# A change to a kernel

A Trainium2 kernel in Tile. Each change is traced through the code before it is run; then its result is given, and at the end why.

## The inputs

From the reference program:

~~~python
D_MODEL = 1024
BATCH = 1
SEQ = 256
DEPTH = 2
ATTN_HEADS = 16
HEAD_DIM = 64
ATTN_WIDTH = ATTN_HEADS * HEAD_DIM
IDX_HEADS = 8
IDX_DIM = 64
IDX_SCALE = (IDX_HEADS ** -0.5) * (IDX_DIM ** -0.5)
TOPK_MAX = 256
Q_BLOCK = 128
ROPE_THETA = 10000.0
D_INNER = 2 * D_MODEL
SSM_HEAD_DIM = 64
SSM_HEADS = D_INNER // SSM_HEAD_DIM
SSM_GROUPS = 4
HEADS_PER_GROUP = SSM_HEADS // SSM_GROUPS
D_STATE = 128
SSM_CONV = 4
SSM_CHUNK = 256
XBC_WIDTH = D_INNER + 2 * SSM_GROUPS * D_STATE
D_FF = 2816
FFN_CONV = 3
EPS = 1e-6
SPLITS = (ATTN_WIDTH, ATTN_WIDTH, ATTN_WIDTH, IDX_HEADS * IDX_DIM, IDX_DIM, IDX_HEADS,
          D_INNER, XBC_WIDTH, SSM_HEADS, D_MODEL, D_MODEL)
IN_WIDTH = sum(SPLITS)
SPLIT_POINTS = tuple(int(v) for v in np.cumsum(SPLITS)[:-1])
DEPTH_2 = 1
N_HEADS = D_MODEL // HEAD_DIM
N_MOBA = N_HEADS // 4
N_FOX = (N_HEADS - N_MOBA) // 2
N_DIL = N_HEADS - N_MOBA - N_FOX
N_ALIBI = N_MOBA + N_DIL
MOBA_BLOCK = 256
MOBA_TOPK = 3
MOBA_QCHUNK = 32
def setup_inputs(seed=0):
    out = dict(first_inputs(seed))
    for name, value in second_inputs(seed + 1).items():
        if name != "x":
            out[name + "_2"] = value
    return out
def setup_inputs(seed=0):
    import zlib
    import numpy as np
    out = dict(_drawn_inputs(seed))
    spreads = {}
    factors = {'q_norm_g': 7.449,
     'k_norm_g': 7.283,
     'ssm_conv_b': 8.0,
     'd_skip': 3.242,
     'ffn_conv_b': 8.0,
     'attn_norm_2': 2.978,
     'q_gain_2': 6.313,
     'k_gain_2': 6.254,
     'out_gain_2': 4.468,
     'mlp_norm_2': 3.542}
    for name, (base, spread) in spreads.items():
        noise = np.random.default_rng([zlib.crc32(name.encode()), seed]).standard_normal(out[name].shape)
        drawn = base * np.exp(spread * noise) if base else spread * noise
        out[name] = __import__('jax').numpy.asarray(drawn.astype(out[name].dtype))
    for name, factor in factors.items():
        out[name] = (out[name] * factor).astype(out[name].dtype)
    return out
~~~

## The kernel

This version passes the check below. Parts that the changes do not touch are left out, as marked.

~~~python
from contextlib import ExitStack
import numpy as np
import concourse.bass as bass
import concourse.tile as tile
from concourse import mybir
from concourse._compat import with_exitstack
F32 = mybir.dt.float32
F32R = mybir.dt.float32r
I32 = mybir.dt.int32
AF = mybir.ActivationFunctionType
OP = mybir.AluOpType
AX = mybir.AxisListType
P = 128
T = 256
TS = T + 2
D = 1024
KD = 8
HEADS = 16
HD = 64
IDX_HEADS = 8
IDX_SCALE = (8 ** -0.5) * (64 ** -0.5)
N_KEEP = 64
# ... lines 23 to 29 stand in the diff
SPAN = ((0, P), (P, T))
N_DIL = 6
N_MOBA = 4
# ... lines 33 to 40 left out
PCW = _o
@with_exitstack
def block_stack(ctx: ExitStack, tc: tile.TileContext, A, out, dbg=None):
    nc = tc.nc
    pool = ctx.enter_context(tc.tile_pool(name="sb", bufs=1))
    psum = ctx.enter_context(tc.tile_pool(name="ps", bufs=1, space=bass.MemoryType.PSUM))
# ... lines 47 to 59 stand in the diff
            nc.gpsimd.dma_start(dbg[name], ap)
# ... lines 61 to 67 stand in the diff
    ones = kc[:, 256:384]
    inv_freq = kc[:, 640:672]
    onehot = kc[0:64, 672:704]
    par = [sb([P, PCW], f"par{l}") for l in range(2)]
    par2 = sb([P, 24], "par2")
    rows = sb([P, 390], "rows")
    onehotr = sb([64, 32], "onehotr", F32R)
# ... lines 75 to 90 left out
        S.activation(a, a, AF.Exp, scale=-1.0)
        V.tensor_scalar(z, a, 2.0, None, op0=OP.add)
        V.reciprocal(z, z)
        V.tensor_tensor(z, a, z, op=OP.mult)
        V.tensor_tensor(a, z, z, op=OP.mult)
# ... lines 96 to 98 left out
        V.scalar_tensor_tensor(q, q, 1.0, z, op0=OP.add, op1=OP.mult)
# ... lines 100 to 120 left out
        V.tensor_scalar(half, ang, 0.5, None, op0=OP.mult)
        V.tensor_tensor(x2, half, half, op=OP.mult)
# ... lines 123 to 130 left out
        V.scalar_tensor_tensor(ps_, ps_, 1.0, half, op0=OP.add, op1=OP.mult)
# ... lines 132 to 136 left out
        V.scalar_tensor_tensor(sin, pc_, 1.0, ps_, op0=OP.add, op1=OP.mult)
        V.tensor_scalar(sin, sin, 2.0, None, op0=OP.mult)
        V.tensor_tensor(cos, ps_, ps_, op=OP.mult)
# ... lines 140 to 142 left out
        trig.update(cos=cos, sin=sin)
    def rope_tables(g, scale, tag):
# ... lines 145 to 147 left out
        for t in range(2):
# ... lines 149 to 153 left out
            else:
                V.scalar_tensor_tensor(ct[:, t, 0:32], cos[:, t], scale, g[:, 0:32], op0=OP.mult, op1=OP.mult)
                V.scalar_tensor_tensor(ct[:, t, 32:64], cos[:, t], scale, g[:, 32:64], op0=OP.mult, op1=OP.mult)
                V.scalar_tensor_tensor(st[:, t, 0:32], sin[:, t], -scale, g[:, 32:64], op0=OP.mult, op1=OP.mult)
# ... lines 158 to 181 stand in the diff
    def cm(ws, n_tiles, kt_n, xh, xl, evac):
# ... lines 183 to 210 stand in the diff
                    k = hf * 4 + j
                    w = slice(j * width, (j + 1) * width)
                    TE.matmul(acc[:, t], xh(k)[:, tk], wh[:, w], start=k == 0 and t == 0, stop=False)
                    TE.matmul(acc[:, t], xl(k)[:, tk], wh[:, w], start=False, stop=False)
                    TE.matmul(acc[:, t], xh(k)[:, tk], wl[:, w], start=False, stop=k == 7 and t == 1)
            if hf == 1:
                evac(acc)
# ... lines 218 to 250 stand in the diff
        dense = list(dense)
        n = sum(d[1] for d in dense)
        done = at = 0
        for g, _ in dense:
            for _ in g:
                done += 1
                while at < len(side) and at * n < done * len(side):
                    side[at]()
                    at += 1
                background()
        while at < len(side):
            side[at]()
            at += 1
    def some(g, n):
        for _ in range(n):
            next(g)
            background()
    def run(g, items=()):
        items, n = list(items), 0
        for _ in g:
            n += 1
            background()
            while items and items[0][0] <= n:
                items.pop(0)[1]()
        for i in items:
            i[1]()
    ada_work = []
    tick = {"n": 0.0, "per": 1.0}
    def pace(per):
        tick.update(n=0.0, per=per)
    later = []
    def defer(steps, f):
        later.append([steps, f])
    def background():
# ... lines 285 to 289 left out
        if ada_work and tick["n"] >= tick["per"]:
            tick["n"] -= tick["per"]
            ada_work.pop(0)()
    mods = [sb([P, 48], f"mod{l}") for l in range(2)]
    gains = [sb([P, 16], f"gain{l}") for l in range(2)]
    def pcol(l, name):
        a, b = PC[name]
        return par[l][:, a:b]
    def ada_steps(l, tags=None):
# ... lines 299 to 311 stand in the diff
                    V.scalar_tensor_tensor(gain[:, i:i + 1], mod[:, 8 + i:9 + i], 1.0, pcol(l, "norm1_g")[:, i:i + 1],
                                           op0=OP.add, op1=OP.mult)
                    return
                s = slice(2 * i, 2 * i + 2)
                V.tensor_tensor(mod[:, s], mod[:, s], par[l][:, s], op=OP.add)
                if 16 <= i < 20:
                    c = 2 * i - 32
                    V.scalar_tensor_tensor(gain[:, 8 + c:10 + c], mod[:, s], 1.0, pcol(l, "norm2_g")[:, c:c + 2],
# ... lines 320 to 322 left out
    class Norm:
        def __init__(self, n, inv_n, keep=False, then=None, lag=1):
            self.n, self.inv_n, self.seen, self.keep, self.then, self.lag = n, inv_n, 0, keep, then, lag
        def add(self, x):
            self.seen += 1
            sq = sb([P, T], "nacc" if self.seen == 1 else "t1k", bufs=2 if self.seen == 1 else 9)
# ... lines 329 to 351 stand in the diff
        def spread(self):
            pb = ps_sd()
            for t in range(2):
                TE.matmul(pb[:, t * P:(t + 1) * P], bc(self.tok[:, t:t + 1], [P, P]), ident, start=True, stop=True)
            self.rows = pb[:, 0:T]
            if self.keep:
                self.rows = sb([P, T], "nrows")
                S.copy(self.rows, pb[:, 0:T])
# ... lines 360 to 366 stand in the diff
            self.l = sb([P, KD, T], "H1", F32R)
        def add(self, k, rows, gain, shift):
            a = sb([P, T], "t1k", bufs=9)
            V.scalar_tensor_tensor(a, xT[:, k], gain[:, k:k + 1], rows, op0=OP.mult, op1=OP.mult)
            if shift is None:
                split_act(a, self.h[:, k], self.l[:, k])
                return
            S.activation(self.h[:, k], a, AF.Identity, bias=shift[:, k:k + 1])
            V.scalar_tensor_tensor(self.l[:, k], a, shift[:, k:k + 1], self.h[:, k].bitcast(F32),
                                   op0=OP.add, op1=OP.subtract)
        def all(self, rows, gain, shift):
            for k in range(KD):
                self.add(k, rows, gain, shift)
        def parts(self):
# ... lines 381 to 385 left out
        def add(self, k, gain, shift):
            h, l = self.h[:, k], self.l[:, k]
            S.activation(h[:, 0:T], xT[:, k], AF.Copy, scale=gain[:, k:k + 1])
            V.scalar_tensor_tensor(l[:, 0:T], xT[:, k], gain[:, k:k + 1], h[:, 0:T].bitcast(F32),
                                   op0=OP.mult, op1=OP.subtract)
            if shift is not None:
                c = bc(shift[:, k:k + 1], [P, 2])
                V.tensor_copy(h[:, T:TS], c)
                V.tensor_tensor(l[:, T:TS], c, h[:, T:TS].bitcast(F32), op=OP.subtract)
    def behind(norm, shifted, ev, n):
        def f(acc):
            u = sb([P, T], "t1k", bufs=9)
            V.tensor_tensor(u, acc[:, 0:T], norm.rows, op=OP.mult)
            if shifted:
                b = sb([P, 1], "sft", bufs=4)
                V.tensor_copy(b, acc[:, T:T + 1])
                S.activation(u, u, AF.Identity, bias=b)
            ev(n, u)
        return f
    def transpose_heads(src, dst, n_pairs):
        def f():
            pt = ps_sd()
            for j in range(n_pairs):
                for t in range(2):
                    TE.transpose(pt[:, j * T + t * P: j * T + (t + 1) * P], src[:, t, j * P:(j + 1) * P], ident)
            for j in range(n_pairs):
                S.copy(dst(j), pt[:, j * T:(j + 1) * T])
        defer(4, f)
    def rope(acc, nh, ct, st, res):
        a4 = acc.rearrange("p t (h d) -> p t h d", d=HD)
        w = nh * HD
        t1 = res.rearrange("p t (h d) -> p t h d", d=HD)
        t2 = sb([P, 2, 256], "rp2", bufs=2)[:, :, 0:w].rearrange("p t (h d) -> p t h d", d=HD)
        def tab(x, lo, hi):
            return bc(x[:, :, lo:hi].unsqueeze(2), [P, 2, nh, hi - lo])
        V.tensor_tensor(t1, a4, tab(ct, 0, 64), op=OP.mult)
        V.tensor_tensor(t2[:, :, :, 0:32], a4[:, :, :, 32:64], tab(st, 0, 32), op=OP.mult)
# ... lines 423 to 437 stand in the diff
            V.tensor_tensor(y.rearrange("p (t h) -> p t h", t=2), y.rearrange("p (t h) -> p t h", t=2),
                            bc(tok.unsqueeze(2), [P, 2, nh]), op=OP.mult)
        return y
    def by_head(dst, src, r, nh):
        V.tensor_tensor(dst.rearrange("p t (h d) -> p t h d", d=HD),
                        src.rearrange("p t (h d) -> p t h d", d=HD),
                        bc(r.rearrange("p (t h) -> p t h", t=2).unsqueeze(3), [P, 2, nh, HD]), op=OP.mult)
    def softmax_steps(p, qt, kt, v, logits, o_evac):
        st = {}
        def scores():
            pr = sb([P, 2, 384], "P0", bufs=2)
            nm = sb([P, 4], "nm", bufs=3)
# ... lines 450 to 497 left out
    def first_layer(l, norm, scaled):
        ws = Stream(A[f"w{l}"])
        mod, gain = mods[l], gains[l]
        rw = rows[:, l * 192:(l + 1) * 192]
        g1h = sb([P, 8], "g1h")
        nd = Normed()
        hh, hl = nd.parts()
        oa = None
        def ev_ga(n, acc):
            nonlocal oa
            if oa is None:
                oa = sb([P, KD, T], "O")
# ... lines 510 to 521 stand in the diff
        else:
            g = first(ws, [("c", P, TS)] * 4, *scaled.parts(),
                      [behind(norm, True, ev_ga, n) for n in range(4)])
            some(g, 4)
            nd.all(norm.rows, gain[:, 0:8], mod[:, 0:8])
            run(g)
        wide["on"] = False
        cwh = sb([P, 24, 4], "cwh")
        cbh = sb([P, 24], "cbh")
# ... lines 531 to 535 left out
        qk = [sb([P, T], f"Q{i}") for i in range(16)]
# ... lines 537 to 543 left out
        def ev_iq(i):
            def f(acc):
                r = sb([P, 2, 256], "rp1", bufs=3)
                rope(acc, 4, ic, is_, r)
# ... lines 548 to 553 stand in the diff
            transpose_heads(r, lambda p: ikt, 1)
            V.tensor_scalar(iw, acc[:, :, 64:72], IDX_SCALE, None, op0=OP.mult)
            V.tensor_tensor(dtu, acc[:, :, 72:104], bc(rw[:, 0:32].unsqueeze(1), [P, 2, 32]), op=OP.add)
        qr = [None] * 4
        def ev_q(i):
            def f(acc):
                qr[i] = head_rstd(acc, 4)
                x = sb([P, 2, 256], "rp1", bufs=3)
                rope(acc, 4, qc, qs_, x)
                transpose_heads(x, lambda p: qk[2 * i + p], 2)
            return f
        def ev_k(i):
            def f(acc):
                r = head_rstd(acc, 4)
                x = sb([P, 2, 256], "rp1", bufs=3)
                rope(acc, 4, kc_, ks_, x)
                by_head(x, x, r, 4)
                transpose_heads(x, lambda p: qk[8 + 2 * i + p], 2)
            return f
        def ev_v(i):
# ... lines 574 to 586 stand in the diff
                r = slice(h % 2 * HD, (h % 2 + 1) * HD)
                sc = ps_sd()
                TE.matmul(sc[:, 0:P], iqt[r, h // 2, 0:P], ikt[r, 0:P], start=True, stop=True)
                TE.matmul(sc[:, P:384], iqt[r, h // 2, P:T], ikt[r, 0:T], start=True, stop=True)
                rl = sb([P, 384], "rp2", bufs=2)
                S.activation(rl, sc[:, 0:384], AF.Relu)
                for t in range(2):
                    o, w = SPAN[t]
                    prev = cneg[:, T - w:T] if h == 0 else work[t]
# ... lines 596 to 612 stand in the diff
            ath[p] = sb([P, T], f"Q{p}", F32R)
            atl[p] = sb([P, T], f"Q{8 + p}", F32R)
            split_act(po, ath[p], atl[p])
        def logits(p, t, j, sc, dst, nm, sm):
            o, w = SPAN[t]
            h4 = 2 * p % 4 + j
# ... lines 619 to 626 stand in the diff
            ch = n + 16 if n < 8 else n - 8
            dst = bcm[:, n] if n < 8 else xs[ch // 8][:, ch % 8]
            c = sb([P, T], "t1k", bufs=9)
            S.activation(c, acc, AF.Identity, scale=cwh[:, ch, 3:4], bias=cbh[:, ch:ch + 1])
# ... lines 631 to 633 left out
            th = sb([P, T], "t1k", bufs=9)
# ... lines 635 to 637 left out
            th = sb([P, T], "t1k", bufs=9)
# ... lines 639 to 642 left out
        weave([(group(i), 6) for i in range(1, 4)] + [(cm(ws, 24, 8, hh, hl, ev_xbc), 24)], side)
# ... lines 644 to 648 left out
        core = {}
        def steps_dt():
# ... lines 651 to 654 left out
            ae = sb([P, 32], "ae")
            S.activation(ae, rw[:, 32:64], AF.Exp)
            a2 = sb([P, 2, 2, 32], "a2")
# ... lines 658 to 663 stand in the diff
            csf = sb([64, T], "csf")
            S.copy(csf, pc[0:64, 0:T])
# ... lines 666 to 677 stand in the diff
                TE.matmul(pcb[:, 0:T], bcm[:, g, 0:P], bcm[:, 4 + g], start=True, stop=True)
                TE.matmul(pcb[:, T:384], bcm[:, g, P:T], bcm[:, 4 + g, P:T], start=True, stop=True)
# ... lines 680 to 683 left out
                for t in range(2):
                    px = ps_sd()
# ... lines 686 to 688 left out
                    V.tensor_tensor(xd[:, t].rearrange("p (h d) -> p h d", d=HD),
                                    px.rearrange("p (h d) -> p h d", d=HD),
                                    bc(core["dt"][:, t, 8 * g:8 * g + 8].unsqueeze(2), [P, 8, HD]), op=OP.mult)
                core.update(cb=cb, xd=xd)
            return f
        def pair(c):
            w = {}
            def weights():
                pd = ps_sd()
# ... lines 698 to 705 stand in the diff
                V.tensor_tensor(e, e, bc(core["cb"].unsqueeze(1), [P, 2, 384]), op=OP.mult)
                w["w"], w["xd"] = e, core["xd"]
            def product():
                py = ps_sd()
                for j in range(2):
                    h = 2 * c + j
                    r = slice(j * HD, (j + 1) * HD)
                    hc = slice((h % 8) * HD, (h % 8 + 1) * HD)
# ... lines 714 to 718 left out
        def group_items(g):
            a, b = zip(*[pair(c) for c in range(4 * g, 4 * g + 4)])
            return [group_start(g), a[0], a[1], b[0], a[2], b[1], a[3], b[2], b[3]]
        def group_end(g):
            def then(rows):
                if g % 2 == 0:
                    yl.append(sb([P, KD, T], ("B2", "B3")[g // 2], F32R))
                for c in range(4 * g, 4 * g + 4):
                    x = xs[c // 8][:, c % 8]
                    V.scalar_tensor_tensor(x, x, gs[:, c:c + 1], rows, op0=OP.mult, op1=OP.mult)
# ... lines 729 to 735 stand in the diff
        gs = sb([P, 16], "gs")
        V.tensor_scalar(gs, pcol(l, "ssm_g"), 0.5, None, op0=OP.mult)
        tg = {}
        def ev_gate(n, acc):
            th = sb([P, T], "tg", bufs=3)
            S.activation(th, acc, AF.Tanh, scale=0.5)
# ... lines 742 to 755 stand in the diff
            show("oa", oa[:, 0]), show("y0", xs[0][:, 0]), show("dt", core["dt"]), show("ncs", core["ncs"])
        mh = sb([P, KD, T], "S0", F32R)
        ml = sb([P, KD, T], "S1", F32R)
        def ev_os(i):
            def f(n, acc):
                k = 2 * i + n
                b = sb([P, T], "t1k", bufs=9)
                V.scalar_tensor_tensor(b, tg[n], 1.0, acc, op0=OP.add, op1=OP.mult)
# ... lines 764 to 780 stand in the diff
        if l == 0:
            show("x_mid", xT)
        nd = Normed()
        hh, hl = nd.parts()
        fwh = sb([P, 22, 3], "fwh")
        fbh = sb([P, 22], "fbh")
# ... lines 787 to 791 left out
        def ev_up(n, acc):
# ... lines 793 to 795 left out
            c = sb([P, T], "t1k", bufs=9)
# ... lines 797 to 803 left out
            th = sb([P, T], "t1k", bufs=9)
# ... lines 805 to 807 left out
            split_act(th, ph[i], pl[i])
        pace(1e9)
        g = first(ws, [("c", P, TS)] * 4, *sc.parts(), [behind(norm, True, ev_up, n) for n in range(4)])
        some(g, 4)
        nd.all(norm.rows, gain[:, 8:16], mod[:, 24:32])
        ph = hi_tiles(22, ("M",))
# ... lines 814 to 820 stand in the diff
            norm2.add(xT[:, n])
            if l == 0:
# ... lines 823 to 829 stand in the diff
    def second_layer(norm, sc):
        tabs = sb([P, 3, T], "cact")
        nc.sync.dma_start(tabs, A["tables"])
        dist, dist_dil, mult_dil = tabs[:, 0], tabs[:, 1], tabs[:, 2]
        ws = Stream(A["w2"])
        nd = Normed()
        hh, hl = nd.parts()
        qk = [sb([P, T], f"Q{i}") for i in range(16)]
# ... lines 838 to 843 left out
            def f(acc):
                r = head_rstd(acc, 4, late and late.tok)
                x = sb([P, 2, 256], "rp1", bufs=3)
                V.tensor_tensor(x, acc, bc(gains[:, which, i * 256:(i + 1) * 256].unsqueeze(1), [P, 2, 256]),
                                op=OP.mult)
                by_head(x, x, r, 4)
                transpose_heads(x, lambda p: qk[8 * which + 2 * i + p], 2)
            return f
        def ev_v(i, late=None):
            def f(acc):
                dst = v[:, :, i * 256:(i + 1) * 256]
                if late is None:
                    S.copy(dst, acc)
                    return
                for t in range(2):
                    S.activation(dst[:, t], acc[:, t], AF.Copy, scale=late.tok[:, t:t + 1])
            return f
        g = first(ws, [("t", 256)] * 3, *sc.parts(), [ev_qk(0, 0, norm), ev_qk(0, 1, norm), ev_v(0, norm)])
        some(g, 8)
        nd.all(norm.rows, par2[:, 0:8], None)
        run(g)
        gf = sb([P, 3, T], "O")
        def ev_g(n, acc):
# ... lines 867 to 874 stand in the diff
                w = slice(6 * k, 6 * k + 6)
                TE.matmul(acc, wh[:, w], hh(k), start=k == 0, stop=False)
                TE.matmul(acc, wh[:, w], hl(k), start=False, stop=False)
                TE.matmul(acc, wl[:, w], hh(k), start=False, stop=k == 7)
            ft = sb([6, T], "t1k", bufs=9)
            S.copy(ft, acc)
            gate["ft"] = ft
        def forget_log():
# ... lines 883 to 894 left out
        def forget_sums():
# ... lines 896 to 899 left out
            cum = sb([32, T], "csf")
            S.copy(cum, pc[0:32, 0:T])
            gate["cum"] = cum
        def forget_tables():
# ... lines 904 to 915 left out
        def o_evac(p, po):
            S.copy(y[:, p], po)
        def logits(p):
            def f(p, t, j, sc, dst, nm, sm):
# ... lines 920 to 936 left out
                else:
                    S.activation(dst, dst, AF.Exp, bias=nm)
                    V.scalar_tensor_tensor(dst, dst, 1.0, mult_dil[:, lo:T], op0=OP.mult, op1=OP.mult,
                                           accum_out=sm)
# ... lines 941 to 945 left out
        yl = [None] * KD
        def group_norm(a, b):
            def then(rows):
                for k in range(a, b):
                    V.scalar_tensor_tensor(y[:, k], y[:, k], og[:, k:k + 1], rows, op0=OP.mult, op1=OP.mult)
                    if a == 2:
                        V.scalar_tensor_tensor(y[:, k], gf[:, k - 2], 1.0, y[:, k], op0=OP.add, op1=OP.mult)
                    yh[k] = sb([P, T], f"Q{k}", F32R)
# ... lines 954 to 960 stand in the diff
        def group_steps():
            for i, evs in ((1, (0, 1)), (2, (0, 1)), (1, (2,)), (3, (0, 1)), (2, (2,)), (3, (2,))):
                for e in evs:
# ... lines 964 to 977 stand in the diff
            norm.add(xT[:, n])
            sc.add(n, par2[:, 16:24], None)
        wide["on"] = True
        run(first(ws, [("c", P, T)] * 4, lambda k: yh[k], lambda k: yl[k],
                  [lambda acc, n=n: ev_out(n, acc[:, 0:T]) for n in range(4)]))
        run(cm(ws, 4, 8, lambda k: yh[k], lambda k: yl[k], lambda n, acc: ev_out(n + 4, acc)))
        show("x2", xT)
        nd = Normed()
        hh, hl = nd.parts()
        ph = pl = None
        def ev_up(n, acc):
            r = sb([P, T], "t1k", bufs=9)
# ... lines 990 to 994 left out
        nd.all(norm.rows, par2[:, 16:24], None)
        ph = hi_tiles(32, ("S0", "S1"))
        pl = lo_tiles(32, ("B2", "B3", "M", "O"))
        run(g)
        run(cm(ws, 28, 8, hh, hl, lambda n, acc: ev_up(n + 4, acc)))
        def ev_down(n, acc):
            V.tensor_tensor(xT[:, n], acc, xT[:, n], op=OP.add)
# ... lines 1002 to 1010 stand in the diff
def _cm(w, tiles=None):
    k, n = w.shape
    b = w.reshape(k // P, P, n // P, P).transpose(1, 2, 0, 3)
    if tiles is not None:
        b = b[:, tiles]
    return b.reshape(P, -1)
def _first(ws):
    return _tm(np.concatenate(ws, axis=1))
def _tm(w):
    return w.reshape(KD, P, -1).transpose(1, 0, 2).reshape(P, -1)
def _cols(v):
    return v.reshape(-1, P).T
# ... lines 1023 to 1033 stand in the diff
    up = i["w_up"][l]
    parts += [_first([i["w_out"][l][:, 128 * n:128 * n + 128] for n in range(4)]), _cm(i["w_out"][l], [4, 5, 6, 7]), _first([up[:, 128 * n:128 * n + 128] for n in (0, 22, 1, 23)]),
              _cm(up, [t for n in range(2, 22) for t in (n, 22 + n)]), _cm(i["w_down"][l])]
    return np.concatenate(parts, axis=1)
def _pack_second(i):
    w = i["w_in_2"][0]
    parts = [_first([w[:, c:c + 256] for c in (0, 1024, 2048)]), _tm(w[:, 3072:3078])]
    parts += [_tm(w[:, 1024 * c + 256 * j:1024 * c + 256 * j + 256])
# ... lines 1042 to 1045 left out
    return np.concatenate(parts, axis=1)
# ... lines 1047 to 1065 left out
def _layout(i):
# ... lines 1067 to 1072 left out
    rows = []
# ... lines 1074 to 1103 left out
~~~

## The check

Each version is built for the chip and then run in the instruction-level simulator with its race detector on. The run must end, and the outputs must be finite and agree with the reference within bounds. A version can fail by a data race, a semaphore race, a deadlock, NaN or inf, wrong values, a read of memory that it has not written, or a refusal by the build. The simulator fills memory that was never written with NaN and refuses most reads of bytes that still belong to an earlier tile. Tile gives a tile its slot at its first write; tiles of one tag take their slots in the order in which the code first writes them, while other ready work may be reordered; a deadlock over slots is found when the kernel is built.

## Change 1, to the kernel above

~~~diff
--- before.py
+++ after.py
@@ -23,7 +23,7 @@
 SSM_HEADS = 32
 D_FF = 2816
 EPS = 1e-6
-RAW = 3
+RAW = 10
 WB = 4
 NEG = -1e30
 TAKEN = -3e38
@@ -47,13 +47,13 @@
     def sb(shape, tag, dtype=F32, bufs=1):
         return pool.tile(list(shape), dtype, tag=tag, name=tag, bufs=bufs)
     def ps_mm():
-        return psum.tile([P, 512], F32, tag="mm", name="mm", bufs=4)
+        return psum.tile([P, 512], F32, tag="mm", name="mm", bufs=5)
     wide = {"on": False, "n": 0}
     def ps_acc():
         wide["n"] += 1
         return ps_sd() if wide["on"] and wide["n"] % 2 else ps_mm()
     def ps_sd():
-        return psum.tile([P, 512], F32, tag="sd", name="sd", bufs=4)
+        return psum.tile([P, 512], F32, tag="sd", name="sd", bufs=3)
     V, S, G, TE = nc.vector, nc.scalar, nc.gpsimd, nc.tensor
     def show(name, ap):
         if dbg is not None and name in dbg:
@@ -61,7 +61,6 @@
     def bc(ap, shape):
         return ap.broadcast_to(list(shape))
     kc = sb([P, 704], "kc")
-    nc.sync.dma_start(kc, A["consts"])
     ident = kc[:, 0:128]
     tri_ones = kc[:, 128:384]
     cneg = kc[:, 384:640]
@@ -158,24 +157,22 @@
                 V.scalar_tensor_tensor(st[:, t, 32:64], sin[:, t], scale, g[:, 0:32], op0=OP.mult, op1=OP.mult)
         return ct, st
     cact = sb([P, 1024], "cact")
-    ctmp = sb([P, 2, 1024], "raw", bufs=RAW)[:, 0]
+    ctmp = sb([P, 1024], "raw", bufs=RAW)
     nc.sync.dma_start(cact, A["c"].partition_broadcast(P))
     S.activation(ctmp, cact, AF.Tanh, scale=0.5)
     V.scalar_tensor_tensor(cact, ctmp, 1.0, cact, op0=OP.add, op1=OP.mult)
     class Stream:
         def __init__(self, ap):
             self.ap, self.at = ap, 0
-        def load(self, n):
-            raw = sb([P, 2048], "raw", bufs=RAW)
-            nc.sync.dma_start(raw[:, 0:n], self.ap[:, self.at:self.at + n])
+        def split(self, n):
+            raw = sb([P, 1024], "raw", bufs=RAW)[:, 0:n]
+            nc.sync.dma_start(raw, self.ap[:, self.at:self.at + n])
             self.at += n
-            return raw
-    def split(raw, n):
-        wh = sb([P, 1024], "wh", F32R, WB)
-        wl = sb([P, 1024], "wl", F32R, WB)
-        S.copy(wh[:, 0:n], raw)
-        V.tensor_tensor(wl[:, 0:n], raw, wh[:, 0:n].bitcast(F32), op=OP.subtract)
-        return wh, wl
+            wh = sb([P, 1024], "wh", F32R, WB)[:, 0:n]
+            wl = raw.bitcast(F32R)
+            S.copy(wh, raw)
+            V.tensor_tensor(wl, raw, wh.bitcast(F32), op=OP.subtract)
+            return wh, wl
     def split_act(src, hi, lo):
         S.copy(hi, src)
         V.tensor_tensor(lo, src, hi.bitcast(F32), op=OP.subtract)
@@ -183,28 +180,24 @@
         total, at = n_tiles * kt_n, 0
         acc = None
         while at < total:
-            nb = min(16, total - at)
-            raw = ws.load(nb * 128)
-            for h0 in range(0, nb, 8):
-                hb = min(8, nb - h0)
-                wh, wl = split(raw[:, h0 * 128:(h0 + hb) * 128], hb * 128)
-                for b in range(hb):
-                    n, k = divmod(at, kt_n)
-                    if k == 0:
-                        acc = ps_acc()[:, 0:T]
-                    w = slice(b * 128, b * 128 + 128)
-                    TE.matmul(acc, wh[:, w], xh(k), start=k == 0, stop=False)
-                    TE.matmul(acc, wh[:, w], xl(k), start=False, stop=False)
-                    TE.matmul(acc, wl[:, w], xh(k), start=False, stop=k == kt_n - 1)
-                    if k == kt_n - 1:
-                        evac(n, acc)
-                    at += 1
-                yield
+            nb = min(8, total - at)
+            wh, wl = ws.split(nb * 128)
+            for b in range(nb):
+                n, k = divmod(at, kt_n)
+                if k == 0:
+                    acc = ps_acc()[:, 0:T]
+                w = slice(b * 128, b * 128 + 128)
+                TE.matmul(acc, wh[:, w], xh(k), start=k == 0, stop=False)
+                TE.matmul(acc, wh[:, w], xl(k), start=False, stop=False)
+                TE.matmul(acc, wl[:, w], xh(k), start=False, stop=k == kt_n - 1)
+                if k == kt_n - 1:
+                    evac(n, acc)
+                at += 1
+            yield
     def tm(ws, width, xh, xl, evac):
-        raw = ws.load(8 * width)
         acc = ps_mm()[:, 0:2 * width].rearrange("p (t n) -> p t n", t=2)
         for hf in range(2):
-            wh, wl = split(raw[:, hf * 4 * width:(hf + 1) * 4 * width], 4 * width)
+            wh, wl = ws.split(4 * width)
             for t in range(2):
                 tk = slice(t * P, t * P + P)
                 for j in range(4):
@@ -218,33 +211,28 @@
             yield
     def first(ws, items, xh, xl, evacs):
         total = sum(i[1] for i in items)
-        per = min(KD, 2048 // total)
-        part = max(1, 1024 // total)
+        per = min(KD, max(1, 1024 // total))
         acc = [ps_acc() for _ in items]
         for k0 in range(0, KD, per):
-            raw = ws.load(per * total)
-            for k1 in range(0, per, part):
-                m = min(part, per - k1)
-                wh, wl = split(raw[:, k1 * total:(k1 + m) * total], m * total)
-                for j in range(m):
-                    k = k0 + k1 + j
-                    o = j * total
-                    for a, it in zip(acc, items):
-                        w = slice(o, o + it[1])
-                        o += it[1]
-                        if it[0] == "c":
-                            c = slice(0, it[2])
-                            TE.matmul(a[0:it[1], c], wh[:, w], xh(k)[:, c], start=k == 0, stop=False)
-                            TE.matmul(a[0:it[1], c], wh[:, w], xl(k)[:, c], start=False, stop=False)
-                            TE.matmul(a[0:it[1], c], wl[:, w], xh(k)[:, c], start=False, stop=k == KD - 1)
-                            continue
-                        for t in range(2):
-                            tk = slice(t * P, t * P + P)
-                            b = a[:, t * it[1]:(t + 1) * it[1]]
-                            TE.matmul(b, xh(k)[:, tk], wh[:, w], start=k == 0 and t == 0, stop=False)
-                            TE.matmul(b, xl(k)[:, tk], wh[:, w], start=False, stop=False)
-                            TE.matmul(b, xh(k)[:, tk], wl[:, w], start=False, stop=k == KD - 1 and t == 1)
-                yield
+            wh, wl = ws.split(per * total)
+            for k in range(k0, k0 + per):
+                o = (k - k0) * total
+                for a, it in zip(acc, items):
+                    w = slice(o, o + it[1])
+                    o += it[1]
+                    if it[0] == "c":
+                        c = slice(0, it[2])
+                        TE.matmul(a[0:it[1], c], wh[:, w], xh(k)[:, c], start=k == 0, stop=False)
+                        TE.matmul(a[0:it[1], c], wh[:, w], xl(k)[:, c], start=False, stop=False)
+                        TE.matmul(a[0:it[1], c], wl[:, w], xh(k)[:, c], start=False, stop=k == KD - 1)
+                        continue
+                    for t in range(2):
+                        tk = slice(t * P, t * P + P)
+                        b = a[:, t * it[1]:(t + 1) * it[1]]
+                        TE.matmul(b, xh(k)[:, tk], wh[:, w], start=k == 0 and t == 0, stop=False)
+                        TE.matmul(b, xl(k)[:, tk], wh[:, w], start=False, stop=False)
+                        TE.matmul(b, xh(k)[:, tk], wl[:, w], start=False, stop=k == KD - 1 and t == 1)
+            yield
         for a, it, ev in zip(acc, items, evacs):
             ev(a[0:it[1]] if it[0] == "c" else a[:, 0:2 * it[1]].rearrange("p (t n) -> p t n", t=2))
     def weave(dense, side):
@@ -299,13 +287,18 @@
         ws = Stream(A[f"ada{l}"])
         mod, gain = mods[l], gains[l]
         def step(i):
-            def f():
-                raw = sb([P, 2, 1024], tags[i], bufs=1) if tags else sb([P, 2, 1024], "raw", bufs=RAW)
-                nc.sync.dma_start(raw.rearrange("p a b -> p (a b)"), ws.ap[:, i * 2048:(i + 1) * 2048])
+            def f(between=None):
+                if tags:
+                    raw = sb([P, 2, 1024], tags[i])
+                    nc.sync.dma_start(raw.rearrange("p a b -> p (a b)"), ws.ap[:, i * 2048:(i + 1) * 2048])
                 for j in range(2):
                     n = i + 8 * j if i < 8 else 2 * i + j
-                    V.scalar_tensor_tensor(raw[:, j], raw[:, j], 0.5, cact, op0=OP.mult, op1=OP.mult,
-                                           accum_out=mod[:, n:n + 1])
+                    w = raw[:, j] if tags else sb([P, 1024], "raw", bufs=RAW)
+                    if not tags:
+                        nc.sync.dma_start(w, ws.ap[:, (2 * i + j) * 1024:(2 * i + j + 1) * 1024])
+                    V.scalar_tensor_tensor(w, w, 0.5, cact, op0=OP.mult, op1=OP.mult, accum_out=mod[:, n:n + 1])
+                if between:
+                    between()
                 if i < 8:
                     m, b_ = [x.rearrange("p (a b) -> p a b", b=8)[:, :, i] for x in (mod[:, 0:16], par[l][:, 0:16])]
                     V.tensor_tensor(m, m, b_, op=OP.add)
@@ -329,23 +322,22 @@
             S.activation(sq, x, AF.Square)
             if self.seen == 1:
                 self.acc = sq
-            elif self.seen < self.n:
+            else:
                 G.tensor_tensor(self.acc, self.acc, sq, op=OP.add)
-            if self.seen < self.n:
-                return
-            self.last = sq
-            if self.then is None:
-                self.sums()
-                self.spread()
-                return
-            defer(self.lag, self.sums)
-            defer(self.lag + 1, self.spread)
+            if self.seen == self.n:
+                defer(self.lag, self.sums)
+                defer(self.lag + 1, self.spread)
+        def all(self, x):
+            sq = sb([P, KD, T], "H1")
+            S.activation(sq, x, AF.Square)
+            self.acc = sb([P, T], "nacc", bufs=2)
+            V.tensor_reduce(self.acc, sq.rearrange("p k t -> p t k"), AX.X, OP.add)
+            self.sums()
+            self.spread()
         def sums(self):
             ss = ps_sd()
-            for i, a in enumerate((self.acc, self.last)):
-                for t in range(2):
-                    TE.matmul(ss[:, t:t + 1], a[:, t * P:(t + 1) * P], ones[:, 0:1],
-                              start=i == 0 and t == 0, stop=i == 1 and t == 1)
+            for t in range(2):
+                TE.matmul(ss[:, t:t + 1], self.acc[:, t * P:(t + 1) * P], ones[:, 0:1], start=t == 0, stop=t == 1)
             v = sb([P, 2], "nv", bufs=2)
             V.tensor_scalar(v, ss[:, 0:2], self.inv_n, EPS, op0=OP.mult, op1=OP.add)
             self.tok = rsqrt(v, 2)
@@ -360,7 +352,6 @@
             if self.then is not None:
                 self.then(self.rows)
     xT = sb([P, KD, T], "X")
-    nc.scalar.dma_start(xT, A["xT"])
     class Normed:
         def __init__(self):
             self.h = sb([P, KD, T], "H0", F32R)
@@ -423,15 +414,13 @@
         V.tensor_tensor(t2[:, :, :, 32:64], a4[:, :, :, 0:32], tab(st, 32, 64), op=OP.mult)
         G.tensor_tensor(t1, t1, t2, op=OP.add)
     def head_rstd(acc, nh, tok=None):
-        w = nh * HD
-        sq = sb([P, 2, 256], "rp2", bufs=2)[:, :, 0:w]
-        if tok is None:
-            S.activation(sq, acc, AF.Square)
-        else:
-            for t in range(2):
-                S.activation(sq[:, t], acc[:, t], AF.Square, scale=tok[:, t:t + 1])
+        sq = sb([P, 2, 256], "rp2", bufs=2)
         v = sb([P, 2 * nh], "hv", bufs=2)
-        V.tensor_reduce(v, sq.rearrange("p t (h d) -> p (t h) d", d=HD), AX.X, OP.add)
+        for t in range(2):
+            for h in range(nh):
+                c = slice(h * HD, (h + 1) * HD)
+                S.activation(sq[:, t, c], acc[:, t, c], AF.Square, scale=1.0 if tok is None else tok[:, t:t + 1],
+                             accum_out=v[:, t * nh + h:t * nh + h + 1])
         V.tensor_scalar(v, v, 1.0 / HD, EPS, op0=OP.mult, op1=OP.add)
         y = rsqrt(v, 2 * nh)
         if tok is not None:
@@ -510,12 +499,21 @@
             S.activation(oa[:, n], acc, AF.Tanh, scale=0.5)
         if scaled is None:
             steps = ada_steps(0, ["S0", "S1", "M", "O", "B2", "B3", "S0", "S1"])
-            g = first(ws, [("c", P, T)] * 4, hh, hl, [lambda acc, n=n: ev_ga(n, acc[:, 0:T]) for n in range(4)])
+            wide.update(on=True, n=0)
+            g = first(ws, [("c", P, T)] * 8, hh, hl, [lambda acc, n=n: ev_ga(n, acc[:, 0:T]) for n in range(8)])
+            xn = [sb([P, T], f"Q{k}") for k in range(KD)]
+            def norm_x():
+                nc.sync.dma_start(xT, A["xT"])
+                nc.sync.dma_start(kc, A["consts"])
+                nc.sync.dma_start(par[0], A["par0"])
+                norm.all(xT)
+                for k in range(KD):
+                    V.tensor_tensor(xn[k], xT[:, k], norm.rows, op=OP.mult)
             for k in range(KD):
-                steps[k]()
-                nd.add(k, norm.rows, gain[:, 0:8], mod[:, 0:8])
-                if k % 2 == 1:
-                    next(g)
+                steps[k](norm_x if k == 0 else None)
+                S.activation(xn[k], xn[k], AF.Identity, scale=gain[:, k:k + 1], bias=mod[:, k:k + 1])
+                split_act(xn[k], nd.h[:, k], nd.l[:, k])
+                next(g)
             run(g)
             constants()
             rotary()
@@ -548,6 +546,15 @@
                 transpose_heads(r, lambda p: iqt[:, 2 * i + p], 2)
             return f
         def ev_misc(acc):
+            x = sb([P, T], "t1k", bufs=9)
+            S.copy(x[0:104], acc[:, 0:T])
+            def f():
+                pt = ps_sd()
+                for t in range(2):
+                    TE.transpose(pt[:, t * 104:(t + 1) * 104], x[0:104, t * P:(t + 1) * P], ident[0:104, 0:104])
+                misc(pt[:, 0:208].rearrange("p (t n) -> p t n", t=2))
+            defer(2, f)
+        def misc(acc):
             r = sb([P, 2, 256], "rp1", bufs=3)
             rope(acc[:, :, 0:64], 1, ic, is_, r[:, :, 0:64])
             G.tensor_copy(r[:, :, 64:128], r[:, :, 0:64])
@@ -574,13 +581,18 @@
             def f(acc):
                 S.copy(v[:, :, i * 256:(i + 1) * 256], acc)
             return f
+        ada_work.extend(ada_steps(l)[8:24])
+        if l == 0:
+            ada_work.extend(ada_steps(1)[0:8])
+        pace(3)
         for i in range(2):
             run(tm(ws, 256, hh, hl, ev_iq(i)))
-        run(tm(ws, 104, hh, hl, ev_misc))
+        run(first(ws, [("c", 104, T)], hh, hl, [ev_misc]))
         def group(i):
             for ev in (ev_q(i), ev_k(i), ev_v(i)):
                 yield from tm(ws, 256, hh, hl, ev)
         run(group(0))
+        pace(1e9)
         work = [b3[:, 1920:2048], b3[:, 1664:1920]]
         def index_scores(h):
             def f():
@@ -596,17 +608,19 @@
                     V.scalar_tensor_tensor(work[t], rl[:, o:o + w], iw[:, t, h:h + 1], prev,
                                            op0=OP.mult, op1=OP.add)
             return f
-        def keep(t):
+        def keep(t, part):
             def f():
                 o, w = SPAN[t]
-                for _ in range(N_KEEP // 8):
+                for _ in range(2):
                     m8 = sb([P, 8], "m8", bufs=2)
                     V.max(m8, work[t])
                     V.match_replace(work[t], m8, work[t], TAKEN)
+                if part < N_KEEP // 16 - 1:
+                    return
                 V.tensor_scalar(work[t], work[t], -2e38, -NEG, op0=OP.is_gt, op1=OP.mult)
                 V.tensor_tensor(amask[:, o:o + w], work[t], cneg[:, T - w:T], op=OP.subtract)
             return f
-        side = [index_scores(h) for h in range(IDX_HEADS)] + [keep(0), keep(1)]
+        side = [index_scores(h) for h in range(IDX_HEADS)] + [keep(t, i) for i in range(N_KEEP // 16) for t in range(2)]
         ath = [None] * 8
         atl = [None] * 8
         def o_evac(p, po):
@@ -619,8 +633,11 @@
             V.tensor_tensor_reduce(dst, sc, amask[:, o:o + w], qr[p // 2][:, 4 * t + h4:4 * t + h4 + 1], 3e38,
                                    op0=OP.add, op1=OP.min, accum_out=nm)
             S.activation(dst, dst, AF.Exp, scale=-1.0, bias=nm, accum_out=sm)
+        steps = [softmax_steps(p, qk[p], qk[8 + p], v, logits, o_evac) for p in range(8)]
+        side.append(steps[0][0])
         for p in range(8):
-            side += softmax_steps(p, qk[p], qk[8 + p], v, logits, o_evac)
+            side += [steps[p + 1][0]] if p < 7 else []
+            side += steps[p][1:]
         xs = [sb([P, KD, T], f"S{i}") for i in range(2)]
         bcm = sb([P, KD, T], "M")
         def ev_xbc(n, acc):
@@ -658,6 +675,9 @@
             for t in range(2):
                 for d in range(2):
                     V.scalar_tensor_tensor(a2[:, t, d], dt[:, t], -1.0, ae, op0=OP.mult, op1=OP.mult)
+            core.update(dt=dt, a2=a2)
+        def steps_sums():
+            a2 = core["a2"]
             pc = ps_sd()
             TE.matmul(pc[0:64, 0:T], a2[:, 0].rearrange("p a b -> p (a b)"), tri_ones, start=True, stop=False)
             TE.matmul(pc[0:64, P:T], a2[:, 1].rearrange("p a b -> p (a b)"), tri_ones[:, 0:P], start=False, stop=True)
@@ -666,12 +686,15 @@
             cs2 = sb([64, T], "cs2", F32R)
             V.tensor_copy(cs2, csf)
             V.tensor_tensor(cs2[32:64], csf[32:64], cs2[32:64].bitcast(F32), op=OP.subtract)
+            core.update(csf=csf, cs2=cs2)
+        def steps_turned():
+            csf = core["csf"]
             pn = ps_sd()
             for t in range(2):
                 TE.transpose(pn[:, t * 32:(t + 1) * 32], csf[0:32, t * P:(t + 1) * P], ident[0:32, 0:32])
             ncs = sb([P, 2, 32], "ncs")
             V.tensor_scalar(ncs.rearrange("p a b -> p (a b)"), pn[:, 0:64], -1.0, None, op0=OP.mult)
-            core.update(dt=dt, cs2=cs2, ncs=ncs)
+            core.update(ncs=ncs)
         def group_start(g):
             def f():
                 pcb = ps_sd()
@@ -698,8 +721,11 @@
                 e = sb([P, 2, 384], "P0", bufs=2)
                 for j in range(2):
                     h = 2 * c + j
+                    TE.matmul(pd[:, j * T:(j + 1) * T], bc(onehotr[:, h:h + 1], [64, P]), core["cs2"],
+                              start=True, stop=True)
+                for j in range(2):
+                    h = 2 * c + j
                     p = pd[:, j * T:(j + 1) * T]
-                    TE.matmul(p, bc(onehotr[:, h:h + 1], [64, P]), core["cs2"], start=True, stop=True)
                     S.activation(e[:, j, 0:T], p, AF.Abs, bias=core["ncs"][:, 0, h:h + 1])
                     S.activation(e[:, j, T:384], p[:, P:T], AF.Abs, bias=core["ncs"][:, 1, h:h + 1])
                 S.activation(e, e, AF.Exp, scale=-1.0)
@@ -729,7 +755,7 @@
                     yh.append(sb([P, T], f"Q{c}", F32R))
                     split_act(x, yh[c], yl[c // 8][:, c % 8])
             def f():
-                nm = Norm(4, 0.25 / 512, then=then)
+                nm = Norm(4, 0.25 / 512, then=then, lag=2)
                 for c in range(4 * g, 4 * g + 4):
                     nm.add(xs[c // 8][:, c % 8])
             return f
@@ -742,14 +768,14 @@
             tg[n % 2] = th
         def ev_oa(n, acc):
             V.scalar_tensor_tensor(oa[:, n], oa[:, n], 1.0, acc, op0=OP.add, op1=OP.mult)
-        side = [steps_dt] + group_items(0) + group_items(1)
-        ada_work.extend(ada_steps(l)[8:24])
-        if l == 0:
-            ada_work.extend(ada_steps(1)[0:8])
-        pace(3.4 if l == 0 else 3.6)
-        weave([(cm(ws, 4, 8, hh, hl, lambda n, acc: ev_ga(4 + n, acc)), 4),
-               (cm(ws, 8, 8, lambda k: ath[k], lambda k: atl[k], ev_oa), 8)], side)
+        side = [steps_dt, steps_sums, steps_turned] + group_items(0) + group_items(1)
+        pace(4)
+        dense = [(cm(ws, 8, 8, lambda k: ath[k], lambda k: atl[k], ev_oa), 8)]
+        if l > 0:
+            dense.insert(0, (cm(ws, 4, 8, hh, hl, lambda n, acc: ev_ga(4 + n, acc)), 4))
+        weave(dense, side)
         side = group_items(2) + group_items(3)
+        pace(8)
         items = [(1 + 14 * i // 17, f) for i, f in enumerate(side)] + [(4 * g + 4, group_end(g)) for g in range(4)]
         run(cm(ws, 16, 8, hh, hl, ev_z), sorted(items, key=lambda x: x[0]))
         if l == 0:
@@ -764,17 +790,19 @@
                 G.tensor_tensor(oa[:, k], oa[:, k], b, op=OP.add)
                 split_act(oa[:, k], mh[:, k], ml[:, k])
             return f
+        pace(3)
         for i in range(4):
             run(cm(ws, 2, 8, hh, hl, ev_gate))
             run(cm(ws, 2, 16, lambda k: yh[k], lambda k: yl[k // 8][:, k % 8], ev_os(i)))
         V.tensor_scalar(g1h, mod[:, 16:24], 0.5, None, op0=OP.mult)
-        norm = Norm(KD, 1.0 / D, True, lambda r: None, 2)
+        norm = Norm(KD, 1.0 / D, True, lag=3)
         sc = Scaled(("M", "O"))
         def ev_out(n, acc):
             V.scalar_tensor_tensor(xT[:, n], acc, g1h[:, n:n + 1], xT[:, n], op0=OP.mult, op1=OP.add)
             norm.add(xT[:, n])
             sc.add(n, gain[:, 8:16], mod[:, 24:32])
         wide["on"] = True
+        pace(4)
         run(first(ws, [("c", P, T)] * 4, lambda k: mh[:, k], lambda k: ml[:, k],
                   [lambda acc, n=n: ev_out(n, acc[:, 0:T]) for n in range(4)]))
         run(cm(ws, 4, 8, lambda k: mh[:, k], lambda k: ml[:, k], lambda n, acc: ev_out(n + 4, acc)))
@@ -814,7 +842,7 @@
         pl = lo_tiles(22, ("B2", "B3", "S0"))
         run(g)
         run(cm(ws, 40, 8, hh, hl, lambda n, acc: ev_up(n + 4, acc)))
-        norm2 = Norm(KD, 1.0 / D, True, lambda r: None, 2)
+        norm2 = Norm(KD, 1.0 / D, True, lag=3)
         sc = Scaled(("S1", "O"))
         def ev_down(n, acc):
             V.scalar_tensor_tensor(xT[:, n], acc, mod[:, 40 + n:41 + n], xT[:, n], op0=OP.mult, op1=OP.add)
@@ -823,7 +851,7 @@
                 sc.add(n, gains[1][:, 0:8], mods[1][:, 0:8])
             else:
                 sc.add(n, par2[:, 0:8], None)
-        pace(2)
+        pace(3)
         run(cm(ws, 8, 22, lambda k: ph[k], lambda k: pl[k], ev_down))
         show(f"x{l}", xT)
         return norm2, sc
@@ -867,8 +895,7 @@
             S.activation(gf[:, n], acc, AF.Tanh, scale=0.5)
         wide["on"] = False
         gate = {}
-        raw = ws.load(48)
-        wh, wl = split(raw[:, 0:48], 48)
+        wh, wl = ws.split(48)
         def forget_logits():
             acc = ps_sd()[0:6, 0:T]
             for k in range(KD):
@@ -954,7 +981,7 @@
                     yl[k] = sb([P, T], f"Q{8 + k}", F32R)
                     split_act(y[:, k], yh[k], yl[k])
             def f():
-                nm = Norm(b - a, 1.0 / (128 * (b - a)), then=then)
+                nm = Norm(b - a, 1.0 / (128 * (b - a)), then=then, lag=2 if b < KD else 1)
                 for k in range(a, b):
                     nm.add(y[:, k])
             return f
@@ -964,14 +991,14 @@
                     yield from tm(ws, 256, hh, hl, ev_v(i) if e == 2 else ev_qk(i, e))
             yield from cm(ws, 3, 8, hh, hl, ev_g)
         pair = [softmax_steps(p, qk[p], qk[8 + p], v, logits(p), o_evac) for p in range(8)]
-        at = {0: (4, 5, 6), 1: (5, 6, 7), 2: (8, 11, 12), 3: (9, 12, 13), 4: (12, 17, 18), 5: (14, 18, 19),
-              6: (18, 19, 20), 7: (19, 20, 21)}
+        at = {0: (4, 6, 7), 1: (5, 7, 8), 2: (8, 11, 12), 3: (10, 12, 13), 4: (12, 17, 18), 5: (14, 18, 19),
+              6: (18, 20, 21), 7: (19, 21, 22)}
         items = [(at[p][i], pair[p][i]) for p in range(8) for i in range(3)]
-        items += [(1, forget_logits), (2, forget_log), (4, forget_sums), (5, forget_tables),
-                  (9, group_norm(0, 2)), (19, group_norm(2, 5)), (21, group_norm(5, 8))]
+        items += [(1, forget_logits), (3, forget_log), (6, forget_sums), (7, forget_tables),
+                  (9, group_norm(0, 2)), (19, group_norm(2, 5)), (23, group_norm(5, 8))]
         run(group_steps(), sorted(items, key=lambda x: x[0]))
         show("y2", y)
-        norm = Norm(KD, 1.0 / D, True, lambda r: None, 2)
+        norm = Norm(KD, 1.0 / D, True, lag=3)
         sc = Scaled(("S1", "O"))
         def ev_out(n, acc):
             V.tensor_tensor(xT[:, n], acc, xT[:, n], op=OP.add)
@@ -1002,9 +1029,6 @@
             nc.scalar.dma_start(out[:, n], xT[:, n])
         run(cm(ws, 8, 32, lambda k: ph[k], lambda k: pl[k], ev_down))
     norm, scaled = Norm(KD, 1.0 / D, True), None
-    for k in range(KD):
-        norm.add(xT[:, k])
-    nc.sync.dma_start(par[0], A["par0"])
     for l in range(2):
         norm, scaled = first_layer(l, norm, scaled)
     second_layer(norm, scaled)
@@ -1023,11 +1047,11 @@
 def _pack_first(i, l):
     w = i["w_in"][l]
     ga, gm = w[:, 8808:9832], w[:, 9832:10856]
-    parts = [_first([ga[:, 128 * n:128 * n + 128] for n in range(4)]), _tm(w[:, 3072:3328]), _tm(w[:, 3328:3584]),
+    parts = [_first([ga[:, 128 * n:128 * n + 128] for n in range(4 if l else 8)]), _tm(w[:, 3072:3328]), _tm(w[:, 3328:3584]),
              _tm(np.concatenate([w[:, 3584:3656], w[:, 8776:8808]], axis=1))]
     parts += [_tm(w[:, c + 256 * j:c + 256 * j + 256]) for j in range(4) for c in (0, 1024, 2048)]
     parts += [_cm(w[:, 5704:8776], list(range(16, 24)) + list(range(16)))]
-    parts += [_cm(ga, [4, 5, 6, 7]), _cm(i["w_attn_o"][l])]
+    parts += ([_cm(ga, [4, 5, 6, 7])] if l else []) + [_cm(i["w_attn_o"][l])]
     parts.append(_cm(w[:, 3656:5704]))
     for j in range(4):
         parts += [_cm(gm, [2 * j, 2 * j + 1]), _cm(i["w_ssm_o"][l], [2 * j, 2 * j + 1])]
~~~

### Trace

1. The hunks, in order.
- `RAW` goes from 3 to 10, with raw tiles now `[P, 1024]`. PSUM tag "mm" goes from 4 to 5 slots and "sd" from 4 to 3. The early `kc` load is removed.
- `ctmp` becomes `[P, 1024]`. `Stream.split` merges load and split, and `wl` becomes an F32R view of raw, so tag "wl" disappears.
- `cm`, `tm` and `first` take one `ws.split` per block of at most 1024 columns.
- `ada_steps` gets a `between` callback and two `[P, 1024]` raw tiles per untagged step.
- `Norm` gets `all`, a single sums pass, and always defers. The `xT` load moves.
- `head_rstd` uses `accum_out` per head.
- Layer 0's opening makes eight accumulators under `wide`, with `norm_x` and `xn` in Q0..Q7.
- `ev_misc` goes through a transpose. `ada_work` is filled earlier. `keep` is cut in parts and the softmax steps are staggered.
- `steps_dt` is split in three, `pair` issues both matmuls first, and pace, lag and item positions change.
- The tail drops the eight `norm.add` calls and the `par[0]` load. `_pack_first` packs eight ga tiles for layer 0.

2. SBUF for weights. Before: raw 3 × 2048 × 4 = 24,576 bytes, plus wl 4 × 1024 × 4 = 16,384, total 40,960. After: raw 10 × 1024 × 4 = 40,960. The sum is unchanged. Tags Q0..Q7 and H1 existed already, so no large growth follows.

3. `Stream.split`: does the in-place subtract lose raw before the copy has read it? `S.copy(wh, raw)` reads raw on ScalarE; `V.tensor_tensor(wl, raw, wh.bitcast(F32), op=OP.subtract)` reads wh, so it has to follow the copy. Output and first input are the same elements in the same order, and `tensor_tensor` has no 2-port mode by the Trainium skill's VectorE page, so no second half is written early. The largest n is 1024 in `tm` (4 × 256), `cm` (8 × 128) and `first`. This closes.

4. PSUM total. 5 + 3 = 8 slots of `[P, 512]` fp32, 2 KiB each, which is all eight banks that the Trainium skill's PSUM page gives. The build has room. The question is how the tags divide.

5. Layer 0's `first`. `wide.update(on=True, n=0)` runs, then `g = first(ws, [("c", P, T)] * 8, ...)` makes a generator that starts at the first `next(g)`. Between them the steps use `ps_sd` in `norm.all`, not `ps_acc`. `wide["on"] = False` comes only after the if/else. So `acc = [ps_acc() for _ in items]` runs with on = True.
By hand, `wide["n"] += 1` and `ps_sd() if wide["on"] and wide["n"] % 2 else ps_mm()`:
- n = 1: sd (item 0); n = 2: mm (item 1)
- n = 3: sd (item 2); n = 4: mm (item 3)
- n = 5: sd (item 4); n = 6: mm (item 5)
- n = 7: sd (item 6); n = 8: mm (item 7)
That is four sd tiles and four mm tiles. The mm tag has five slots, one spare. The sd tag has three slots.

6. Can the fourth sd tile get a slot? total = 8 × 128 = 1024, so per = min(8, max(1, 1024 // 1024)) = 1, and the outer loop runs k0 = 0..7 with one `ws.split(1024)` each. At k = 0, items 0, 2 and 4 take the three sd slots with their first matmul (`start=k == 0`). Item 6's first matmul needs a fourth. Item 0's tile stays in use until its matmul with `stop=k == KD - 1` at k = 7 and its `ev(...)`, which stands after the whole k loop and reads it into `oa[:, 0]`. So item 6's k = 0 matmul waits for item 0's evacuation.

7. Could other ready work run ahead and free item 0? Suppose the matmuls of items 0, 2 and 4 for k = 1, 2, 3 are brought forward past item 6. Each k needs its own wh tile, `sb([P, 1024], "wh", F32R, WB)` with `WB = 4`. The wh tile of k = 0 is read by item 6 at k = 0 (`wh[:, w]`, w = 768..896), so it is not released. Tiles of k = 0..3 fill the four wh slots, each still awaited by item 6. The wh of k = 4 needs the slot of k = 0. Item 0 at k = 4 needs that wh, item 0's evacuation needs k = 7, item 6 at k = 0 needs item 0's evacuation, and the k = 0 wh needs item 6. The circle closes even with the freest reordering; raw with 10 slots does not help.

8. Are the slots perhaps shared with a spare mm bank? The tags are distinct, "mm" and "sd", in one pool, and without `offset=` tiles share slots only by tag. The fifth mm bank cannot serve an sd tile. Before the change layer 0 used four items, without anything printed setting wide there, and sd had four slots, so nothing of this size existed.

9. `norm.all` first-write order. `nd = Normed()` requests H1 before `sq = sb([P, KD, T], "H1")`, but slots go by first write: sq is written and reduced before `split_act(xn[k], nd.h[:, k], nd.l[:, k])` writes nd.l. `kc`, `xT` and `par[0]` are loaded at the head of `norm_x`; `ident` and `ones` are read after, and `pcol` after `between()`. `sums` and `spread` take two sd tiles, finished by the `nrows` copy because keep is True. This closes.

10. The rest, briefly. `head_rstd` writes `v[:, t * nh + h]` for all 2·nh columns before reading them, with `sq` only scratch. `ev_misc` writes `x[0:104]` and transposes with a 104 × 104 identity into 2 × 104 = 208 columns, matching `misc`. `first` with one 104-wide item has per = min(8, 9) = 8 and 832 columns, the same layout as `_tm`. `_pack_first` gives layer 0 the eight ga tiles and drops the later four, as `dense.insert` under `l > 0` expects. `keep` runs 4 parts × 2 × 8 = 64 values per t. `some(g, 4)` and later four-item `first` calls under `wide` take two sd and two mm, within 3 and 5.

11. Weighing. Only step 5 to 7 fails, and it holds on every schedule: four sd accumulators are all open over eight k steps against three slots, with the wh slots blocking any way round. It lies at the kernel's opening, and slot deadlocks are found when the kernel is built, before any values are computed. The forecast is a deadlock over the "sd" PSUM slots.

Verdict before the run: it deadlocks (chance of passing: 4 in 100).

### Result

The version deadlocked.

~~~text
DeadlockException: Deadlock detected!
Tile sd_132 (needed by I-157, InstMatmult from kernel.py::225) is waiting for a slot of tag 'sd' (without tag= or offset=, a tile's tag is its name) of pool 'ps' (bufs=3); all of that tag's slots are held by sd_126, sd_128, sd_130.
Tile wh_288 (needed by I-289, InstTensorCopy from kernel.py::173) is waiting for a slot of tag 'wh' (without tag= or offset=, a tile's tag is its name) of pool 'sb' (bufs=4); all of that tag's slots are held by wh_136, wh_174, wh_212, wh_250.
Tile ae_10856 (needed by I-10857, InstActivation from kernel.py::673) is waiting for a slot of tag 'ae' (without tag= or offset=, a tile's tag is its name) of pool 'sb' (bufs=1); all of that tag's slots are held by ae_3110.
Tile cwh_8229 (needed by I-8231, InstTensorScalarPtr from kernel.py::529) is waiting for a slot of tag 'cwh' (without tag= or offset=, a tile's tag is its name) of pool 'sb' (bufs=1); all of that tag's slots are held by cwh_483.
Tile cbh_8230 (needed by I-8232, InstTensorScalarPtr from kernel.py::530) is waiting for a slot of tag 'cbh' (without tag= or offset=, a tile's tag is its name) of pool 'sb' (bufs=1); all of that tag's slots are held by cbh_484.
Tile gs_10803 (needed by I-10804, InstTensorScalarPtr from kernel.py::763) is waiting for a slot of tag 'gs' (without tag= or offset=, a tile's tag is its name) of pool 'sb' (bufs=1); all of that tag's slots are held by gs_3057.
Tile fwh_13416 (needed by I-13418, InstTensorScalarPtr from kernel.py::816) is waiting for a slot of tag 'fwh' (without tag= or offset=, a tile's tag is its name) of pool 'sb' (bufs=1); all of that tag's slots are held by fwh_5554.
Tile fbh_13417 (needed by I-13419, InstTensorScalarPtr from kernel.py::817) is waiting for a slot of tag 'fbh' (without tag= or offset=, a tile's tag is its name) of pool 'sb' (bufs=1); all of that tag's slots are held by fbh_5555.
[cut]
~~~

## Trying a fix

Steps 5 to 7 found this: item 6's tile is sd_132, items 0, 2 and 4 hold sd_126, sd_128 and sd_130, and wh_288 is the k = 4 weight tile. Alternation needs four and four, so the 5/3 lines are the fault; 5 + 4 exceeds eight banks.

~~~diff
--- before.py
+++ after.py
@@ -48,5 +48,5 @@
         return pool.tile(list(shape), dtype, tag=tag, name=tag, bufs=bufs)
     def ps_mm():
-        return psum.tile([P, 512], F32, tag="mm", name="mm", bufs=5)
+        return psum.tile([P, 512], F32, tag="mm", name="mm", bufs=4)
     wide = {"on": False, "n": 0}
     def ps_acc():
@@ -54,5 +54,5 @@
         return ps_sd() if wide["on"] and wide["n"] % 2 else ps_mm()
     def ps_sd():
-        return psum.tile([P, 512], F32, tag="sd", name="sd", bufs=3)
+        return psum.tile([P, 512], F32, tag="sd", name="sd", bufs=4)
     V, S, G, TE = nc.vector, nc.scalar, nc.gpsimd, nc.tensor
     def show(name, ap):
~~~

The eight accumulators now take four slots of each tag, and the two sd tiles of `norm.all` are written and read before them. The total stays at eight banks. Printed later calls hold at most four accumulators, so four mm slots suffice. The remaining risk is a second fault hidden behind this build error: the moved loads, the new deferral lags or the reordered steps, some of which rest on left-out lines. Chance of passing: 85 in 100.

The patched version was refused by the build.

~~~text
DOES NOT COMPILE: [INTERNAL_ERROR] [NCC_INLA001] Unhandled exception with message: === BIR verification failed ===
Reason: Instruction output is consumed by FP32r matmult I-141 but is not rounded to FP32r
Instruction: I-135
Opcode: DMACopy
Instruction Source: (DMACopy: I-135)Source Kernel "kernel:"File "kernel.py",line 169
Output index: 0
Argument AP:
Access Pattern: [[1024,128],[1,1024]]
Offset: 0
Memory Location: {raw_134}@SB<0,65248>(128x4096)#Internal DebugInfo: <raw_134||[128, 1024]>
[cut]
~~~

### A second try, on top of the first

The slot deadlock is gone, and a fault that it hid now shows. The printed part of the message says that matmul I-141 takes FP32r data from raw_134, 128 rows of 4096 bytes, into which DMACopy I-135 at line 169 wrote unrounded fp32. The change made `wl = raw.bitcast(F32R)`: the load fills the tile as F32, the subtract overwrites it, and the matmul reads it. The verifier also tests the load's output, although the subtract comes between. Step 3 weighed only order and overlap. The repair needs a `wl` tile written solely by the rounding subtract. Casting in the DMA would lose the exact raw value. Four such tiles take 16,384 bytes, so `RAW` becomes 6: 6 × 4096 + 16,384 = 40,960. No other printed line bitcasts to F32R.

~~~diff
--- before.py
+++ after.py
@@ -24,5 +24,5 @@
 D_FF = 2816
 EPS = 1e-6
-RAW = 10
+RAW = 6
 WB = 4
 NEG = -1e30
@@ -170,5 +170,5 @@
             self.at += n
             wh = sb([P, 1024], "wh", F32R, WB)[:, 0:n]
-            wl = raw.bitcast(F32R)
+            wl = sb([P, 1024], "wl", F32R, WB)[:, 0:n]
             S.copy(wh, raw)
             V.tensor_tensor(wl, raw, wh.bitcast(F32), op=OP.subtract)
~~~

Only the copy and the subtract now write the tiles that the weight matmuls read, both with F32R output, as in the passing kernel. The SBUF sum stays at 40,960 bytes. Six raw slots exceed the two that an untagged ada step takes, and the four wl slots are released with their wh partners. The remaining risk is in the moved loads, the lags and the reordered items. Chance of passing: 86 in 100.

The patched version passed the check.

The run confirms that both build errors are gone and the check is met, though the patched version was not run on a chip. The patch cures both faults for the check. It gives up the 5/3 split, the in-place `wl` and four of the ten raw slots. "Step 3 weighed only order and overlap" is not exact: that step also checked the largest n, 1024. No other printed place needs mending.

## Why change 1 failed

Without `offset=`, the tiles of one pool share slots by tag alone, so each tag needs as many slots as it has tiles open together. The code of `ps_acc` and the eight items of `first` decide this. Before the change layer 0 opened four items, and "sd" had four slots.

The second fault has its own rule. By the build's verifier, a copy or a subtract that writes a memory location from which an FP32r matmul reads must round its output to FP32r. This holds for this kernel's DMA load of the weights too, even where a rounding subtract overwrites the bytes before the matmul. Before the change the load wrote only the raw tile, and the matmuls read separate F32R tiles, "wh" and "wl", which the copy and the subtract wrote.

On a chip. The build stops while the instructions are being ordered, so no program exists and nothing reaches a chip.

The trace in hindsight. The forecast was right, by the real cause; steps 5 to 7 decided it. The message fits step 7, but it does not show that matmuls were brought forward: the copies alone can fill the wh slots. Step 3 closed `raw.bitcast(F32R)` on order, overlap and size. The second run shows that the build refuses that view, so step 11's "Only step 5 to 7 fails" does not hold. Step 1's "always defers" holds for `Norm.add` only: `Norm.all` calls `sums` and `spread` at once. The patched version keeps the rest of the change, so the points of steps 9 and 10 hold in the check, except that step 10's "within 3 and 5" is now 4 and 4.

To carry over. When a change alters the slots per tag or the number of accumulators open together, count by hand how the alternating allocator divides them between the tags; a total of eight PSUM banks does not show that each tag has enough. When a change gives an FP32r matmul a tile to read, check every writer of that tile, a load included, not only the last one.
